# A change to a kernel

A Trainium2 kernel in raw Bass. Each change is traced through the code before it is run; then its result is given, and at the end why.

## The inputs

From the reference program:

~~~python
D_MODEL = 1024
BATCH = 1
SEQ = 1024
DEPTH = 1
D_SSM = 512
SSM_GROUP = 16
N_SSM_GROUPS = D_SSM // SSM_GROUP
SSM_STATE = 64
D_ATTN = D_MODEL - D_SSM
HEAD_DIM = 64
N_Q_HEADS = D_ATTN // HEAD_DIM
N_KV_HEADS = 2
Q_PER_KV = N_Q_HEADS // N_KV_HEADS
KV_DIM = N_KV_HEADS * HEAD_DIM
D_IN = D_SSM + D_ATTN + 2 * KV_DIM
WINDOW = 128
BLOCK = 128
N_BUCKETS = 32
MAX_DISTANCE = 128
D_FF = 2816
CONV_WIDTH = 3
N_MOD = 6
EPS = 1e-6
NEG_INF = -1e30
GRID_W = 64
CTX_LEN = 256
HG_DK = 128
HG_WIDTH = D_MODEL // 2
HG_HEADS = HG_WIDTH // HG_DK
HG_CHUNK = 64
SC_WIDTH = D_MODEL // 4
SC_TAPS = 3
SG_WIDTH = D_MODEL // 4
SG_HEADS = 4
SG_HEAD_DIM = SG_WIDTH // SG_HEADS
SG_CHUNK = 128
MIX_WIDTH = HG_WIDTH + SC_WIDTH + SG_WIDTH
HG_STATE_COLS = 3 * HG_WIDTH
IN_COLS = 5 * HG_WIDTH + 3 * SC_WIDTH + 2 * SG_WIDTH
ALPHA = (2 * DEPTH) ** 0.25
BETA = (8 * DEPTH) ** -0.25
TINY = 1e-30
O_Q = 3 * HG_WIDTH
O_G = 4 * HG_WIDTH
O_SC = 5 * HG_WIDTH
O_SG = O_SC + 3 * SC_WIDTH
def setup_inputs(seed=0):
    out = dict(first_inputs(seed))
    for name, value in second_inputs(seed + 1).items():
        if name != "x":
            out[name + "_2"] = value
    return out
def setup_inputs(seed=0):
    import zlib
    import numpy as np
    out = dict(_drawn_inputs(seed))
    spreads = {}
    factors = {'norm1_w': 3.841,
     'lam_re': 64.0,
     'lam_im': 29.76,
     'log_dt': 35.008,
     'ssm_b_re': 41.672,
     'ssm_b_im': 42.84,
     'ssm_c_re': 43.432,
     'ssm_c_im': 40.272,
     'b_glu': 8.0,
     'q_norm_w': 8.0,
     'k_norm_w': 8.0,
     'sinks': 173.711,
     'out_norm_ssm': 4.94,
     'out_norm_attn': 5.012,
     'norm2_w': 3.887,
     'conv_b': 8.0,
     'ctx_2': 85.911,
     'c_ctx_2': 5.48,
     'hg_norm_g_2': 2.819,
     'sg_ln_g_2': 2.716}
    for name, (base, spread) in spreads.items():
        noise = np.random.default_rng([zlib.crc32(name.encode()), seed]).standard_normal(out[name].shape)
        drawn = base * np.exp(spread * noise) if base else spread * noise
        out[name] = jnp.asarray(drawn.astype(out[name].dtype))
    for name, factor in factors.items():
        out[name] = (out[name] * factor).astype(out[name].dtype)
    return out
~~~

## The kernel

This version passes the check below. Parts that the changes do not touch are left out, as marked.

~~~python
import math
from contextlib import ExitStack
import numpy as np
import concourse.bass as bass
from concourse import mybir
F32 = mybir.dt.float32
BF16 = mybir.dt.bfloat16
I32 = mybir.dt.int32
U32 = mybir.dt.uint32
ALU = mybir.AluOpType
ACT = mybir.ActivationFunctionType
AX = mybir.AxisListType
P = 128
T = 1024
HALF = 512
D = 1024
KD = D // P
EPS = 1e-6
D_SSM, SSM_GROUP, N_GROUPS, SSM_STATE = 512, 16, 32, 64
U_TILES = D_SSM // P
# ... lines 21 to 25 left out
KV_DIM = N_KV * HEAD_DIM
D_IN = D_SSM + D_ATTN + 2 * KV_DIM
# ... lines 28 to 32 left out
FT = D_FF // P
# ... lines 34 to 37 left out
CTX = 256
TT = CTX + T
HG_DK, HG_HEADS, HG_WIDTH = 128, 4, 512
SC_WIDTH, SG_WIDTH, SG_HEADS, SG_HD = 256, 256, 4, 64
IN2 = 5 * HG_WIDTH + 3 * SC_WIDTH + 2 * SG_WIDTH
O_Q, O_G, O_SC = 3 * HG_WIDTH, 4 * HG_WIDTH, 5 * HG_WIDTH
# ... lines 44 to 94 left out
        self.hT = self.sb("hT", [P, 2, KD, TT], BF16)
        self.eps = self.sb("eps", [P, 1])
        self.arena = self.sb("arena", [P, ARENA])
# ... lines 98 to 102 left out
        self.ps = ctx.enter_context(nc.psum_tensor("ps", [P, 8, HALF], F32))
# ... lines 104 to 129 left out
    def ar(self, at, *shape):
        n = int(np.prod(shape))
        assert at + n <= ARENA, (at, n)
        v = self.arena[:, at:at + n]
        names = "abcd"[:len(shape)]
        if len(shape) == 1:
            return v
        return v.rearrange(f"p ({' '.join(names)}) -> p {' '.join(names)}",
                           **{x: s for x, s in zip(names, shape)})
PASSES = ((0, 0), (0, 1), (1, 0))
def split_matmuls(pe, outs, lhs, rhs, n_k, start=True, stop=True, before=None):
    for kt in range(n_k):
        if before is not None:
            before(kt)
        for a, b in PASSES:
            for i, out in enumerate(outs):
                last = pe.matmul(out, lhs(a, kt), rhs(b, kt, i), start=start and kt == 0 and (a, b) == (0, 0),
                                 stop=stop and kt == n_k - 1 and (a, b) == PASSES[-1], skip_group_check=True)
    return last
class WeightStream:
# ... lines 150 to 154 left out
        self.parts = parts
# ... lines 156 to 160 left out
    def load(self, sp, n):
        r = n % self.n_raw
        if n >= self.n_raw:
            sp.wait_ge(self.lo_done, n - self.n_raw + 1)
        w = self.width // len(self.sources[n])
        for i, piece in enumerate(self.sources[n]):
            sp.dma_start(self.raw[:, r, :, i * w:(i + 1) * w], piece).then_inc(self.loaded[r], 16)
    def hi(self, act, n):
        if n >= 2 and self.used is not None:
            act.wait_ge(self.used, n - 1)
        act.wait_ge(self.loaded[n % self.n_raw], self.arrived[n])
        act.activation(self.parts[:, n % 2, 0], self.raw[:, n % self.n_raw], ACT.Copy).then_inc(self.hi_done, 1)
    def lo(self, dve, n):
        dve.wait_ge(self.hi_done, n + 1)
        dve.tensor_tensor(self.parts[:, n % 2, 1], self.raw[:, n % self.n_raw], self.parts[:, n % 2, 0], ALU.subtract)\
           .then_inc(self.lo_done, 1)
    def ready(self, pe, n):
        pe.wait_ge(self.lo_done, n + 1)
    def part(self, n, part, kt):
        return self.parts[:, n % 2, part, kt, :]
def chained(eng, sem, start=0):
# ... lines 182 to 189 left out
def stage_load(k):
# ... lines 191 to 197 left out
    rows_in, made, turned, copied, silu_c, cleared, mod_made, mod_turned, v_ord, exped, subtracted = map(k.sem, (
# ... lines 199 to 212 left out
    for name, n in VECTORS:
        flat, at, done = row_view(name, n), ROW_OF[name], 0
# ... lines 215 to 226 left out
    with nc.Block() as block:
# ... lines 228 to 247 left out
        def _(act):
            for dst, src in loads:
                act.dma_start(dst, src).then_inc(rows_in, 16)
            def squares(first, end):
                for i, n, a, b, t in norm.steps()[first:end]:
                    act.wait_ge(copied, i + 1)
# ... lines 254 to 257 left out
            act.wait_ge(copied, n_units + 2)
# ... lines 259 to 266 left out
        def _(pe):
            pe.wait_ge(made, 4)
            for unit in range(n_units):
                g, f = divmod(unit, KD)
                pe.wait_ge(x_in[g], 16 * 4)
                if unit >= 6:
                    pe.wait_ge(copied, unit - 5)
# ... lines 274 to 283 left out
            pe.wait_ge(copied, n_units - 3)
# ... lines 285 to 292 left out
            pe.sem_inc(norm.summed, 1)
# ... lines 294 to 307 left out
        def _(dve):
            for unit in range(n_units):
                g, f = divmod(unit, KD)
                dve.wait_ge(turned, unit + 1)
                dve.tensor_copy(k.xT[:, f, g * HALF:(g + 1) * HALF], k.ps[:, 2 + unit % 6, :]).then_inc(copied, 1)
            dve.wait_ge(turned, n_units + 1)
            dve.tensor_copy(k.vec[:, 0:min(N_ROWS, 4 * P)], k.ps[:, 0, 0:min(N_ROWS, 4 * P)]).then_inc(copied, 1)
            dve.tensor_copy(k.vec[:, 4 * P:N_ROWS], k.ps[:, 1, 0:N_ROWS - 4 * P]).then_inc(copied, 1)
            dve.wait_ge(copied, n_units + 2)
# ... lines 317 to 327 left out
            dve.sem_inc(norm.used, KD)
# ... lines 329 to 334 left out
class LateModulation:
    def __init__(self, k):
# ... lines 337 to 342 left out
        self.made, self.taken, self.cleared, self.order = map(k.sem, ("late_made", "late_taken", "late_cleared", "late_order"))
# ... lines 344 to 353 left out
    def clear_other(self, dve):
        dve.memset(self.k.ps[:, 6, 0:CTX // 4], 0.0).then_inc(self.cleared, 1)
# ... lines 356 to 385 left out
def scratch_x(k):
    flat = k.xT[:, :, :].rearrange("p k t -> p (k t)")
    def at(start, *shape):
# ... lines 389 to 394 left out
class Norm:
    def __init__(self, k, gain_index, src, dst, tiles, width, shift, weight, scale, centre=False, tokens=T, tmp_at=0,
# ... lines 397 to 399 left out
        self.shift, self.weight, self.scale, self.centre, self.split, self.keep = shift, weight, scale, centre, split, keep
# ... lines 401 to 406 left out
        if centre:
            self.totalled, self.meaned, self.centred = map(k.sem, ("totalled", "meaned", "centred"))
        if scale is not None:
            self.v_ord = k.sem("v_ord")
        if split is None or keep:
            self.final = k.sem("final")
        (self.sqd, self.used, self.summed, self.normed, self.logged, self.rooted, self.hi_done, self.ready) = map(
            k.sem, ("sqd", "used", "summed", "normed", "logged", "rooted", "hi_done", "norm_ready"))
# ... lines 415 to 458 left out
    def act_square(self, act, i, a, b, t):
# ... lines 460 to 463 left out
        if self.dst is None and self.split is not None and i == self.tiles:
            act.wait_ge(self.ready, self.tiles)
# ... lines 466 to 532 left out
    def dve_scale(self, dve, i, n, a, b, t):
        if t == 0:
            dve.wait_ge(self.rooted, n + 1)
        if self.dst is None and t >= 4:
            dve.wait_ge(self.ready, i - 3)
        dve.scalar_tensor_tensor(self.scaled(i, a, b, t), self.centred_src(t)[:, a:b], self.weight(t), self.rstd[:, a:b],
                                 ALU.mult, ALU.mult).then_inc(self.normed, 1)
    def dve_split(self, dve, i, n, a, b, t):
        value, hi, lo = self.scaled(i, a, b, t), self.split(t, 0)[:, a:b], self.split(t, 1)[:, a:b]
# ... lines 542 to 544 left out
        if self.keep or self.shift is None:
            dve.tensor_tensor(lo, value, hi, ALU.subtract).then_inc(self.ready, 1)
        else:
            dve.scalar_tensor_tensor(lo, value, self.shift(t), hi, ALU.add, ALU.subtract).then_inc(self.ready, 1)
# ... lines 549 to 557 left out
    def wait_parts(self, pe, half, t):
        pe.wait_ge(self.ready, half * self.tiles + t + 1)
# ... lines 560 to 586 left out
def stream_units(k, pe, stream, units, rhs, made, read, wait_parts=None):
# ... lines 588 to 608 left out
def views_hT(k):
    flat = k.hT[:, :, :, :].rearrange("p s a b -> p (s a b)").bitcast(F32)
    def at(start, *shape):
# ... lines 612 to 670 left out
        for part in TWO_PI:
# ... lines 672 to 745 left out
def stage_project(k):
# ... lines 747 to 768 left out
    stream = WeightStream(k, [[w_src[:, :, n * P:(n + 1) * P]] for n in range(U_TILES)] + [[w_src[:, :, k_at + KV_DIM:D_IN]]],
                          made_u, A_STREAM, None,
                          parts=k.hT[:, :, :, 0:CTX].rearrange("p s k (r n) -> p r s k n", r=2))
    (loaded, ones_set, bias_made, copied, stored, fetched, mark_set, unmark_made, unmark_taken, ldt_in,
     sel_set, spread, spread_taken, b_in, read, sqd, summed, averaged, logged, rooted, v_ord, root_ready, spread_back, scaled,
     swapped, v_made, zeroed) = map(k.sem, (
# ... lines 775 to 778 left out
    with nc.Block() as block:
        @block.sync
        def _(sp):
# ... lines 782 to 796 left out
            sp.wait_ge(copied, 1)
# ... lines 798 to 832 left out
        def _(pe):
# ... lines 834 to 900 left out
            pe.wait_ge(copied, 1)
# ... lines 902 to 946 left out
        def _(dve):
# ... lines 948 to 964 left out
            dve.tensor_copy(rows[0:N_Q, :], k.ps[0:N_Q, 7, P:P + RB][:, ::-1]).then_inc(copied, 1)
            dve.tensor_copy(k.sink[:, :], k.ps[:, 5, 0:N_Q]).then_inc(spread_taken, 1)
            params.step_sizes(k.ps[:, 5, N_Q:N_Q + S_TILES])
            dve.sem_inc(spread_taken, 1)
# ... lines 969 to 1020 left out
def stage_attention(k):
# ... lines 1022 to 1035 left out
    OUT_PIECES = 12
    (scored, scores_read, maxed, exped, summed, turned, turned_read, mixed, mixed_read, v_ord) = map(
        k.sem, ("scored", "scores_read", "maxed", "exped", "summed", "turned", "turned_read", "mixed", "mixed_read", "v_ord"))
    def keys(n):
        return (0, WINDOW) if n == 0 else ((n - 1) * WINDOW, 2 * WINDOW)
    with nc.Block() as block:
# ... lines 1042 to 1050 left out
        def _(pe):
# ... lines 1052 to 1074 left out
            def mix(i):
# ... lines 1076 to 1102 left out
        def _(act):
# ... lines 1104 to 1111 left out
            for i, (n, g) in enumerate(units):
# ... lines 1113 to 1123 left out
                if i < OUT_PIECES:
                    piece = out_w[:, i * (len_out // OUT_PIECES):(i + 1) * (len_out // OUT_PIECES)]
                    act.activation(piece, k.eps[:, 0:1].to_broadcast((P, len_out // OUT_PIECES)), ACT.Copy, scale=0.0)
        @block.vector
        def _(dve):
            link = chained(dve, v_ord)
            def logits_of(i):
# ... lines 1131 to 1142 left out
                dve.sem_inc(scores_read, 1)
# ... lines 1144 to 1147 left out
                dve.sem_inc(maxed, 1)
# ... lines 1149 to 1192 left out
        self.half = lambda g: slice(64 * g, 64 * g + 64)
# ... lines 1194 to 1197 left out
        half, power, b_bar = self.half, self.params.power, self.params.b_bar
# ... lines 1199 to 1219 left out
def stage_ssm(k):
# ... lines 1221 to 1237 left out
    (c_turned, c_taken, b_turned, b_taken, w_ready, kern_clear, kern_made, kern_taken, kern_ready,
     x_made, rotated, states_ready, y_made, y_taken, v_ord) = map(k.sem, (
# ... lines 1240 to 1246 left out
    half = lambda g: slice(64 * g, 64 * g + 64)
    late_at = lambda q, first, end: range(LATE_ATT + 4 + 5 * q + first, LATE_ATT + 4 + 5 * q + end)
    with nc.Block() as block:
# ... lines 1250 to 1362 left out
        def _(dve):
# ... lines 1364 to 1369 left out
            for first, end, x1, x2 in ((0, STEP - 1, p1, p2), (STEP - 1, STEP, last1, last2)):
# ... lines 1371 to 1379 left out
                dve.sem_inc(w_ready, 1)
# ... lines 1381 to 1426 left out
F_G = 0
F_S = F_G + FT * T
# ... lines 1429 to 1432 left out
class OutProjection:
    def __init__(self, k, name, gate, raw_at, parts_at, banks=6, first_raw=None, first_tile=0, first_slot=0):
# ... lines 1435 to 1441 left out
        self.hi_done, self.lo_done, self.made, self.read = map(k.sem, ("out_hi", "out_lo", "out_made", "out_read"))
    def raw_of(self, n):
        return self.first_raw[:, n] if n < 2 and self.first_raw is not None else self.raw[:, n % 2]
    def load(self, sp, n):
        if n >= (2 if self.first_raw is None else 4):
            sp.wait_ge(self.lo_done, n - 1)
        sp.dma_start(self.raw_of(n), self.src[n]).then_inc(self.loaded[n % 2], 16)
    def sync(self, sp, first=0):
        for n in range(first, KD):
            self.load(sp, n)
    def hi(self, act, n):
        act.wait_ge(self.loaded[n % 2], 16 * (n // 2 + 1))
        act.activation(self.w[:, self.slot(n), 0], self.raw_of(n), ACT.Copy).then_inc(self.hi_done, 1)
    def lo(self, dve, n):
        dve.wait_ge(self.hi_done, n + 1)
        dve.tensor_tensor(self.w[:, self.slot(n), 1], self.raw_of(n), self.w[:, self.slot(n), 0], ALU.subtract).then_inc(self.lo_done, 1)
    def bank(self, half, n):
        return self.k.ps[:, (KD * half + n) % self.banks, :]
    def unit(self, pe, half, n, before=None):
# ... lines 1461 to 1464 left out
        split_matmuls(pe, [self.bank(half, n)], lambda s, kt: self.w[:, self.slot(n), s, self.tile(kt), :],
                      lambda s, kt, _: self.k.hT[:, s, self.tile(kt), half * HALF:(half + 1) * HALF], KD, before=before)\
            .then_inc(self.made, 1)
    def begin_unit(self, pe, n, before):
        pe.wait_ge(self.lo_done, n + 1)
        split_matmuls(pe, [self.bank(0, n)], lambda s, kt: self.w[:, self.slot(n), s, self.tile(kt), :],
                      lambda s, kt, _: self.k.hT[:, s, self.tile(kt), 0:HALF], KD - 1, stop=False, before=before)
    def end_unit(self, pe, n):
        last = KD - 1
        split_matmuls(pe, [self.bank(0, n)], lambda s, _: self.w[:, self.slot(n), s, self.tile(last), :],
                      lambda s, _, i: self.k.hT[:, s, self.tile(last), 0:HALF], 1, start=False).then_inc(self.made, 1)
# ... lines 1476 to 1479 left out
class DownByHalves:
# ... lines 1481 to 1494 left out
        self.loaded, self.hi, self.lo, self.made, self.read, self.first_loaded, self.first_hi_done, self.first_lo_done = map(
            k.sem, ("down_loaded", "down_hi", "down_lo", "down_made", "down_read", "first_loaded", "first_hi", "first_lo"))
# ... lines 1497 to 1503 left out
    def first_hi(self, act, f):
        act.wait_ge(self.first_loaded, 32)
        act.wait_ge(f.made[0], FT // 2 + 1)
        for i, (raw, parts) in enumerate(self.first_splits()):
            if i == 1:
                act.wait_ge(f.done[0], FT // 2 + 1)
            act.activation(parts[:, 0], raw, ACT.Copy).then_inc(self.first_hi_done, 1)
    def first_lo(self, dve):
        for i, (raw, parts) in enumerate(self.first_splits()):
            dve.wait_ge(self.first_hi_done, i + 1)
            dve.tensor_tensor(parts[:, 1], raw, parts[:, 0], ALU.subtract).then_inc(self.first_lo_done, 1)
    def sync(self, sp, ahead_of=None):
# ... lines 1516 to 1529 left out
    def split_hi(self, act, u):
# ... lines 1531 to 1535 left out
        for raw, parts in self.splits(u):
            last = act.activation(parts[0], raw, ACT.Copy)
        last.then_inc(self.hi, 1)
    def split_lo(self, dve, u):
        dve.wait_ge(self.hi, u)
        for raw, parts in self.splits(u):
            last = dve.tensor_tensor(parts[1], raw, parts[0], ALU.subtract)
        last.then_inc(self.lo, 1)
    def part(self, u, s, kt):
        if u % 2:
            return self.w_odd[:, s, kt, :]
        if (u, kt) == (0, FT - 1):
            return self.last_row[:, s, 0, :]
        i = kt >= self.FIRST
        return self.w_even[i][:, s, kt - self.FIRST * i, :]
    def span(self, pe, u, first, end, before=None):
        cols = slice((u // KD) * HALF, (u // KD + 1) * HALF)
        for kt in range(first, end):
# ... lines 1554 to 1571 left out
    def unit(self, pe, u, before=None):
# ... lines 1573 to 1578 left out
    def update(self, dve, u):
        half, n = divmod(u, KD)
        x = self.k.xT[:, n, half * HALF:(half + 1) * HALF]
        dve.wait_ge(self.made, u + 1)
        dve.scalar_tensor_tensor(x, self.bank(u), self.gate(n), x, ALU.mult, ALU.add).then_inc(self.read, 1)
class ShortConvWeights:
# ... lines 1585 to 1591 stand in the diff
        self.loaded = [k.sem(f"short_in{n}") for n in range(len(columns))]
        self.hi_done, self.lo_done = map(k.sem, ("short_hi", "short_lo"))
    def load(self, sp, n):
        sp.dma_start(self.raw[n], self.src[n]).then_inc(self.loaded[n], 16)
    def hi(self, act, n):
        act.wait_ge(self.loaded[n], 16)
        act.activation(self.parts[n][:, 0], self.raw[n], ACT.Copy).then_inc(self.hi_done, 1)
    def lo(self, dve, n):
        dve.wait_ge(self.hi_done, n + 1)
        dve.tensor_tensor(self.parts[n][:, 1], self.raw[n], self.parts[n][:, 0], ALU.subtract).then_inc(self.lo_done, 1)
class Ffn:
    def __init__(self, k, w_name, n_taps, convolve, finish):
# ... lines 1604 to 1606 left out
        self.w = k.ar(F_S, 4 * KD * P).bitcast(BF16).rearrange("p (b s h k n) -> p b s h k n", b=2, s=2, h=2, n=P)
        self.conv = k.ar(F_C, 4, T)
        self.src = k.ins[w_name].rearrange("o (k p) (s j n) -> j s p (o k) n", p=P, s=2, n=P)
        self.loaded, self.hi, self.lo, self.made, self.centre, self.conved, self.acted, self.g_hi, self.done = (
            [k.sem(f"{name}{b}") for b in range(2)] for name in
            ("loaded", "hi", "lo", "made", "centre", "conved", "acted", "g_hi", "done"))
        self.v_ord = k.sem("v_ord")
# ... lines 1614 to 1626 left out
    def pe_begin(self, pe):
        pe.sem_inc(self.made[0], 1)
        pe.sem_inc(self.made[1], 1)
    def part(self, pe, b, half, s, before=None):
        return split_matmuls(pe, [self.k.ps[:, 4 * b + 2 * s + half, :]], lambda part, kt: self.w[:, b, s, part, kt, :],
                             lambda part, kt, _: self.k.hT[:, part, kt, half * HALF:(half + 1) * HALF], KD, before=before)
# ... lines 1633 to 1635 left out
    def pe_first_half(self, pe, wait_parts, after):
        for b in range(2):
            pe.wait_ge(self.lo[b], 1 + b)
            pe.wait_ge(self.done[b], 1)
            for s in range(2):
                self.part(pe, b, 0, s, (lambda kt: wait_parts(pe, 0, kt)) if b == s == 0 else None)
                after(b, s)
    def pe_rest(self, pe, wait_parts):
        for b in range(2):
            for s in range(2):
                last = self.part(pe, b, 1, s, (lambda kt: wait_parts(pe, 1, kt)) if b == s == 0 else None)
# ... lines 1647 to 1656 left out
    def split_hi(self, act, i, b):
        act.wait_ge(self.loaded[b], i * 32 + 32)
        act.wait_ge(self.made[b], i + 1)
        act.activation(self.w[:, b, :, 0], self.raw, ACT.Copy).then_inc(self.hi[b], 1)
# ... lines 1661 to 1671 left out
    def act(self, act, down, split_first=False):
# ... lines 1673 to 1685 left out
    def split_lo(self, dve, i, b):
        dve.wait_ge(self.hi[b], i + 1)
        dve.tensor_tensor(self.w[:, b, :, 1], self.raw, self.w[:, b, :, 0], ALU.subtract).then_inc(self.lo[b], 1)
    def dve_unit(self, dve, i, b, between=None):
        dve.wait_ge(self.centre[b], i + 1)
# ... lines 1691 to 1700 left out
    def dve_begin(self, dve):
        dve.sem_inc(self.done[0], 1)
        dve.sem_inc(self.done[1], 1)
        dve.sem_inc(self.lo[1], 1)
    def dve(self, dve, down, split_first=False):
# ... lines 1706 to 1718 left out
def conv_causal(k, engine, eng, j, c, p, sems):
# ... lines 1720 to 1726 left out
    v_ord, base, conved = sems
    n = 0
    for tap in (1, 0):
        lag = 2 - tap
        for s in range(2):
            if tap == 0:
                eng.wait_ge(v_ord, base + s + 1)
# ... lines 1734 to 1736 left out
            last.then_inc(v_ord, 1)
    eng.wait_ge(v_ord, base + n)
    eng.sem_inc(conved, 1)
# ... lines 1740 to 1744 left out
def conv_grid(k, engine, eng, j, c, p, sems):
# ... lines 1746 to 1750 left out
    v_ord, base, conved = sems
# ... lines 1752 to 1754 left out
    for di in (-1, 0, 1):
        for dj in (-1, 0, 1):
# ... lines 1757 to 1761 left out
            eng.scalar_tensor_tensor(to, src[:, r0 + di:r1 + di, c0 + dj:c1 + dj],
                                     w[:, 3 * (di + 1) + dj + 1, bass.ds(j, 1)], to, ALU.mult, ALU.add).then_inc(v_ord, 1)
            n += 1
            eng.wait_ge(v_ord, base + n)
    eng.sem_inc(conved, 1)
# ... lines 1767 to 1771 left out
B_MIX = 0
B_FREE = KD * T
B_MOD = B_FREE + 4 * T
B_SHORT = B_MOD + KD * T + KD * CTX
# ... lines 1776 to 1783 stand in the diff
    z = k.ar(A_U, U_TILES, T)
    glu_raw, glu_w = glu_weights(k)
    glu_part = lambda s, n: glu_w[:, s, :, n * P:(n + 1) * P]
    gate = k.ar(26 * T, 4, HALF)
    units = [(half, n) for half in range(2) for n in range(U_TILES)]
    columns = lambda half: slice(half * HALF, (half + 1) * HALF)
    z_hi, z_lo, glu_hi, glu_lo, glu_made, gated, z_done = map(
        k.sem, ("z_hi", "z_lo", "glu_hi", "glu_lo", "glu_made", "gated", "z_done"))
    attn = k.attention_norm
    z_norm = Norm(k, None, lambda t: z[:, t, :], lambda t: z[:, t, :], U_TILES, D_SSM, shift=None,
                  weight=lambda t: k.col("out_norm_ssm", t), scale=None, tmp_at=10 * T,
                  split=lambda t, s: k.hT[:, s, t, 0:T], sum_banks=(6, 7))
    out = OutProjection(k, "w_out", lambda n: k.mod1[:, 2, n:n + 1], 8 * T, 14 * T, first_tile=U_TILES, first_slot=2)
    norm = Norm(k, 0, lambda t: k.xT[:, t, :], lambda t: k.ar(0, KD, T)[:, t, :], KD, D,
                shift=lambda t: k.mod1[:, 3, t:t + 1], weight=lambda t: k.gain[:, 0, t:t + 1],
                scale=(k.mod1[:, 4, :], k.col("norm2_w", 0, KD)), tmp_at=F_C, split=lambda t, s: k.hT[:, s, t, 0:T],
                sum_banks=(6, 7))
    f = Ffn(k, "w_up", 4, conv_causal, finish_silu)
    down = DownByHalves(k, "w_down", lambda j: k.mod1[:, 5, j:j + 1])
    ctx_rows, ctx = hT_rows(k)[:, 0:CCH * KD, 0:P], hT_rows(k)[:, 0:KD, CTX // 2:CTX // 2 + CTX]
    ctx_dram = nc.dram_tensor("ctx_parts", (P, 2, KD, CTX), BF16).ap()
    c_norm = Norm(k, 1, lambda t: ctx[:, t, :], None, KD, D, shift=lambda t: k.mod2[:, 0, t, 1:2],
                  weight=lambda t: k.gain[:, 1, t:t + 1], scale=(k.mod2[:, 1, :, 1], None), centre=True, tokens=CTX,
                  split=lambda t, s: k.hT[:, s, t, 0:CTX], sum_banks=(7, 7, 7, 7))
    c_norm.sq = hT_rows(k)[:, KD:KD + 4, CTX // 2:CTX // 2 + CTX]
    c_norm.rstd = hT_rows(k)[:, KD + 4, CTX // 2:CTX // 2 + CTX]
    ctx_in, ctx_turned, ctx_copied, ctx_saved, ctx_back = map(
        k.sem, ("ctx_in", "ctx_turned", "ctx_copied", "ctx_saved", "ctx_back"))
    m_norm = Norm(k, 0, lambda t: k.xT[:, t, :], None, KD, D, shift=lambda t: k.mod2[:, 0, t, 0:1],
                  weight=lambda t: k.gain[:, 0, t:t + 1], scale=(k.mod2[:, 1, :, 0], None), centre=True,
                  tmp_at=F_S + 2 * FT * P, split=lambda t, s: k.hT[:, s, t, CTX:TT], sum_banks=(6, 7, 6, 7))
    n_t = SC_WIDTH // P
    parts = [(part, t) for t in range(n_t) for part in (1, 2)]
    short = ShortConvWeights(k, [O_SC + part * SC_WIDTH + t * P for part, t in parts])
# ... lines 1818 to 1825 stand in the diff
        def _(sp):
            def context(u):
                if u == 4:
                    for c in range(CCH):
                        sp.dma_start(ctx_rows[:, c * KD:(c + 1) * KD, :],
                                     ins["ctx_2"].rearrange("o (t p) (e n) -> p (o t) e n", p=P, n=P)[:, c]).then_inc(ctx_in, 16)
                if u == 10:
                    sp.wait_ge(c_norm.ready, KD)
                    sp.dma_start(ctx_dram, k.hT[:, :, :, 0:CTX]).then_inc(ctx_saved, 16)
            out.load(sp, 0)
            out.load(sp, 1)
            sp.wait_ge(glu_lo, U_TILES)
            sp.dma_start(k.xT[:, :, :], k.x_kept).then_inc(k.x_back, 16)
            out.sync(sp, 2)
            f.sync(sp, down)
# ... lines 1841 to 1848 stand in the diff
            sp.wait_ge(m_norm.centred, 2 * KD)
            sp.dma_start(k.x_kept, k.xT[:, :, :]).then_inc(k.x_saved, 16)
            sp.wait_ge(made, 1)
            sp.dma_start(k.hT[:, :, :, 0:CTX], ctx_dram).then_inc(ctx_back, 16)
            sp.wait_ge(ctx_back, 16)
        @block.tensor
        def _(pe):
# ... lines 1856 to 1891 left out
            for u in range(2, 2 * KD):
# ... lines 1893 to 1909 left out
                down.unit(pe, u, before)
            def short_unit(n, half, before=None):
                return split_matmuls(pe, [k.ps[:, 2 * (n % 4) + half, :]], lambda s, kt: short.parts[n][:, s, kt, :],
                                     lambda s, kt, _: k.hT[:, s, kt, CTX + half * HALF:CTX + (half + 1) * HALF], KD,
                                     before=before)
            m_norm.wait_parts(pe, 0, KD - 1)
            for n in range(4):
# ... lines 1917 to 1921 left out
                pe.wait_ge(short.lo_done, n + 1)
                pe.wait_ge(down.read, min(2 * n + 13, 2 * KD))
                short_unit(n, 0, before)
# ... lines 1925 to 1930 stand in the diff
                half, n = units[i]
                act.wait_ge(glu_made, i + 1)
                if i >= 4:
# ... lines 1934 to 1944 left out
            for half, t in units:
# ... lines 1946 to 1948 left out
                act.activation(k.hT[:, 0, t, columns(half)], z[:, t, columns(half)], ACT.Copy).then_inc(z_hi, 1)
# ... lines 1950 to 1982 left out
            f.act(act, down)
            load_log_and_exp(act)
            for u in range(2, 2 * KD):
                down.split_hi(act, u)
# ... lines 1987 to 1992 left out
                if u == KD + 2:
                    m_norm.act_root(act, 0)
                if u == KD + 3:
# ... lines 1996 to 2003 stand in the diff
            short.hi(act, 2)
            for i, n, a, b, t in squares[4:]:
                m_norm.act_square(act, i, a, b, t)
            short.hi(act, 3)
            m_norm.act_root(act, 1)
            m_norm.act_affine(act, (1,))
            act.wait_ge(gate_loaded, 16)
            act.activation(gate_parts[:, 0], gate_raw, ACT.Copy).then_inc(gate_hi, 1)
            for t in range(n_t):
                act.wait_ge(made, 2 * t + 1)
                act.activation(gate_c[:, t, :], pair(k, 2 * t), ACT.Copy).then_inc(copied, 1)
                act.wait_ge(x_ready, t + 1)
                act.activation(y[:, t, :], x[:, t, :], ACT.Copy, scale=k.col("sc_conv_w_2", n_t + t)).then_inc(centre, 1)
        @block.vector
        def _(dve):
            link = chained(dve, v_ord)
# ... lines 2020 to 2083 left out
            def total(u):
                half, t = divmod(u, KD)
                dve.wait_ge(down.read, u + 1)
# ... lines 2087 to 2094 left out
            for u in range(2 * KD):
# ... lines 2096 to 2099 left out
                if u == 0:
                    down.split_lo(dve, 2)
                elif 2 <= u < last_u:
                    down.split_lo(dve, u + 1)
                if u == KD + 2:
                    m_norm.dve_finish(dve, (0,), range(0, 4))
                if u == KD + 3:
# ... lines 2107 to 2112 stand in the diff
                        dve.tensor_copy(ctx[:, t:t + 2, :], k.ps[:, 4 + t // 2, :].rearrange("p (a b) -> p a b", a=2))\
                           .then_inc(ctx_copied, 1)
                    dve.wait_ge(ctx_copied, 4)
                    for i, h, a, b, t in c_norm.steps((0,)):
# ... lines 2117 to 2119 left out
                if u == 7:
                    c_norm.dve_finish(dve, (0,))
                down.update(dve, u)
# ... lines 2123 to 2139 stand in the diff
                dve.tensor_tensor(x[:, t, :], pair(k, 2 * t + 1), gate_c[:, t, :], ALU.mult).then_inc(x_ready, 1)
                dve.wait_ge(centre, t + 1)
                link(dve.scalar_tensor_tensor(y[:, t, 1:T], x[:, t, 0:T - 1], k.col("sc_conv_w_2", t),
# ... lines 2143 to 2146 left out
        def _(pool):
            pool.wait_ge(norm.ready, 2 * KD)
            pool.memset(k.masks[:, :, :, :], 0.0).then_inc(masked, 1)
            pool.wait_ge(masked, 1)
            n = 1
            for l, m in enumerate(LEVELS):
                for d in range(2):
                    quarter = k.masks[:, d, l, :].rearrange("p (b h r) -> p b h r", h=2, r=m)[:, :, 1 - d, :]
                    pool.memset(quarter, 1.0).then_inc(masked, 1)
                    n += 1
                    pool.wait_ge(masked, n)
                    for base, sign in ((-m * d, 1), (m * d + m - 1, -1)):
                        pool.affine_select(out=quarter, in_=quarter, compare_op=ALU.is_ge, fill=0.0, base=base,
                                           pattern=[[-2 * m * sign, P // (2 * m)], [0, m]],
# ... lines 2161 to 2166 stand in the diff
        self.tile = [HG_HEADS, HG_HEADS + 1, HG_HEADS + 2]
        src = k.ins["w_in_2"].rearrange("o (k p) n -> p (o k) n", p=P)
        self.src = [src[:, :, c:c + P] for c in self.columns]
        self.raw = [scratch_x(k)(2 * i * T, KD, P) for i in range(3)]
        self.parts = [scratch_x(k)((2 * i + 1) * T, KD * P).bitcast(BF16).rearrange("p (s k n) -> p s k n", s=2, k=KD)
                      for i in range(3)]
        self.loaded = [k.sem(f"late_gate_in{i}") for i in range(3)]
        self.hi_done, self.lo_done, self.filled = map(k.sem, ("late_gate_hi", "late_gate_lo", "late_gate_filled"))
    def load(self, sp, i):
        sp.dma_start(self.raw[i], self.src[i]).then_inc(self.loaded[i], 16)
    def hi(self, act, i):
        act.wait_ge(self.loaded[i], 16)
        act.activation(self.parts[i][:, 0], self.raw[i], ACT.Copy).then_inc(self.hi_done, 1)
    def lo(self, dve, i):
        dve.wait_ge(self.hi_done, i + 1)
        dve.tensor_tensor(self.parts[i][:, 1], self.raw[i], self.parts[i][:, 0], ALU.subtract).then_inc(self.lo_done, 1)
def stage_spatial_gate(k):
    nc, ins = k.nc, k.ins
    n_t, nb = SG_WIDTH // P, T // P
    HB, HG = nb // 2, nb // 2 * SG_HEADS
    _, parts = gate_weights(k)
    at = B_MOD
# ... lines 2189 to 2191 left out
    at = B_SHORT
# ... lines 2193 to 2198 left out
    mix = k.ar(B_MIX, KD, T)
    (loaded, v_made, v_taken, prep, prepared, made, u_taken, centred, squared, to_root, rooted, normed, mixed, evacuated, turned,
     v_ord) = map(k.sem, (
# ... lines 2202 to 2205 left out
    stream = k.recurrent_weights = WeightStream(
        k, [[w_src[:, :, s * HG_WIDTH + h * P:s * HG_WIDTH + (h + 1) * P]] for h in range(HG_HEADS) for s in (1, 0, 3, 2, 4)],
        None, B_FREE, B_FREE + KD * P, n_raw=1)
    blocks = lambda x, i: x[:, HB * i:HB * i + HB, :].rearrange("p b n -> p (b n)")
    with nc.Block() as block:
        @block.sync
        def _(sp):
            sp.dma_start(ws, ins["sg_w_2"].rearrange("o g t s -> t (o g) s")).then_inc(loaded, 16)
            sp.dma_start(rows[0:1, 0:SG_WIDTH], ins["sg_ln_g_2"]).then_inc(loaded, 16)
            sp.dma_start(rows[0:1, SG_WIDTH:2 * SG_WIDTH], ins["sg_ln_b_2"]).then_inc(loaded, 16)
            sp.dma_start(rows[0:1, 2 * SG_WIDTH:], ins["sg_b_2"].rearrange("o g t -> o (g t)")).then_inc(loaded, 16)
            for n in range(2):
                stream.load(sp, n)
            sp.wait_ge(k.x_saved, 32)
            for i in range(len(late_gates.columns)):
# ... lines 2221 to 2230 stand in the diff
            for g in range(SG_HEADS):
                last = pe.transpose(k.ps[:, 4, g * P:(g + 1) * P], ws[:, g, :], k.ident[:, :])
            last.then_inc(prep, 1)
            pe.matmul(k.ps[:, 5, :], k.ones[0:1, :], rows[0:1, 0:2 * SG_WIDTH], start=True, stop=True).then_inc(prep, 1)
            for g in range(SG_HEADS):
                last = pe.matmul(k.ps[:, 6, g:g + 1], rows[0:1, 2 * SG_WIDTH + g * P:2 * SG_WIDTH + (g + 1) * P],
# ... lines 2237 to 2239 left out
            split_matmuls(pe, [k.ps[:, half, :] for half in range(2)], lambda s, kt: parts[:, s, kt, 0:P],
                          lambda s, kt, half: k.hT[:, s, kt, CTX + half * HALF:CTX + (half + 1) * HALF], KD)\
# ... lines 2242 to 2249 left out
            pe.wait_ge(u_taken, 1)
            pe.wait_ge(v_taken, 2)
            for i in range(2):
# ... lines 2253 to 2261 stand in the diff
                act.wait_ge(v_made, i + 1)
                act.activation(blocks(v, i), k.ps[:, 2 * i:2 * i + 2, :].rearrange("p b n -> p (b n)"), ACT.Copy)\
                   .then_inc(v_taken, 1)
# ... lines 2265 to 2299 left out
        def _(dve):
            link = chained(dve, v_ord)
            for i in range(2):
# ... lines 2303 to 2316 left out
                for j, op in enumerate((ALU.mult, ALU.add)):
                    link(dve.tensor_tensor(vb, vb, gb[:, j:j + 1, :].to_broadcast((P, HB, SG_WIDTH)), op))
                dve.sem_inc(normed, 1)
                stream.lo(dve, i)
            late_gates.lo(dve, 0)
            for i in range(2):
                half = slice(i * HALF, (i + 1) * HALF)
# ... lines 2324 to 2332 stand in the diff
    at = [B_FREE]
    def take(*shape):
        v = k.ar(at[0], *shape)
        at[0] += int(np.prod(shape))
# ... lines 2337 to 2350 left out
    mix = k.ar(B_MIX, KD, T)
# ... lines 2352 to 2354 left out
    stream = k.recurrent_weights
    Z0, Z1, V0, V1, QUERY, GATE = "z0", "z1", "v0", "v1", "q", "g"
    PIECES = ({Z0: 0, Z1: 0, V0: 1, V1: 1, QUERY: 2}, {Z0: 3, Z1: 3, GATE: 4})
# ... lines 2358 to 2379 left out
    made = [k.sem(f"made{i}") for i in range(3)]
# ... lines 2381 to 2395 left out
    (silu_done, q_scaled, v_done, l_ready, sp_ready, k_raw, lt_ready, k_ready, b_ready, kh_sub, kh_exp, kh_ready,
     kt_done, g_exp, qh_exp, qh_ready, sub_done, exp_done, x_ready, selected, inter_made, o_made, sq_done,
     root_ready, o_free, a_ord, v_ord, states_ready) = map(k.sem, (
# ... lines 2399 to 2407 left out
    with nc.Block() as block:
        @block.sync
        def _(sp):
# ... lines 2411 to 2418 left out
            sp.wait_ge(x_ready, NL * (last_unit + 1))
# ... lines 2420 to 2422 left out
        def _(pe):
# ... lines 2424 to 2447 left out
            def level(n, l):
                pe.wait_ge(x_ready, NL * n + l + 1)
# ... lines 2450 to 2452 left out
            def sum_of_squares(n, h):
# ... lines 2454 to 2456 left out
                for half in range(2):
                    last = pe.matmul(banks(job)[:, half * HALF:(half + 1) * HALF], k.ones[:, :],
                                     root[:, half * HALF:(half + 1) * HALF], start=True, stop=True)
                last.then_inc(made[slot(job)[0]], 1)
            def fill(n):
# ... lines 2462 to 2465 left out
                pe.wait_ge(late_gates.lo_done, i + 1)
                wait_free(pe, job)
                spans = [(b, min(b + HALF, e)) for b in range(a, e, HALF)]
# ... lines 2469 to 2475 stand in the diff
                halves = (range(8), range(8, NCH))
                pe.wait_ge(kh_ready, n + 1)
                for i in range(2):
# ... lines 2479 to 2481 left out
                chunk_job((n, "level", NL), range(T // P), lambda out, c: pe.matmul(
                    out, keys[:, n % 2, CTX + c * P:CTX + (c + 1) * P], q[:, h % 2, c * P:(c + 1) * P],
# ... lines 2484 to 2521 left out
        def _(act):
# ... lines 2523 to 2526 left out
            def signal(job, done):
                s, use = slot(job)
                act.wait_ge(read[s], use + 1)
                act.sem_inc(done, 1)
# ... lines 2531 to 2599 left out
            def tile_parts_hi(i):
                t = out.tile(i)
                act.activation(k.hT[:, 0, t, 0:T], mix[:, t, :], ACT.Copy).then_inc(tile_hi, 1)
# ... lines 2603 to 2654 left out
            act.wait_ge(mix_ready, HG_HEADS)
            tile_parts_hi(KD - 1)
        @block.vector
        def _(dve):
# ... lines 2659 to 2722 left out
            def weigh(n, l):
# ... lines 2724 to 2727 left out
                dve.tensor_tensor(queries_side, queries_side, halves_of(q[:, h % 2, :], LEVELS[l])[1 - d], ALU.mult)\
                   .then_inc(x_ready, 1)
# ... lines 2730 to 2749 left out
            def chain_states(n):
# ... lines 2751 to 2767 left out
                dve.sem_inc(states_ready, 1)
                for i in range(2):
                    dve.sem_inc(read[slot((n, "kv", i))[0]], 1)
            def finish(h):
                dve.wait_ge(root_ready, h + 1)
                link(dve.tensor_tensor(root, o_ps, root, ALU.mult))
                dve.sem_inc(o_free, 1)
# ... lines 2775 to 2777 left out
            def take_fill(n):
# ... lines 2779 to 2786 left out
                dve.sem_inc(late_gates.filled, 1)
# ... lines 2788 to 2798 left out
            for n, (h, d) in enumerate(units):
# ... lines 2800 to 2838 left out
                dve.sem_inc(selected, 1)
# ... lines 2840 to 2845 left out
            def tile_parts_lo(i):
                t = out.tile(i)
                dve.wait_ge(tile_hi, i + 1)
                dve.tensor_tensor(k.hT[:, 1, t, 0:T], mix[:, t, :], k.hT[:, 0, t, 0:T], ALU.subtract).then_inc(tile_lo, 1)
# ... lines 2850 to 2855 left out
def stage_mix2_ffn2_store(k):
    nc, ins = k.nc, k.ins
    mix = k.ar(B_MIX, KD, T)
    parts = lambda s, t: k.hT[:, s, t, 0:T]
# ... lines 2860 to 2865 left out
    l_norm = Norm(k, 1, lambda t: k.xT[:, t, :], None, KD, D, shift=None, weight=lambda t: k.col("ln1_g_2", t), scale=None,
                  centre=True, tmp_at=20 * T, sum_banks=(6, 5, 6, 5), eps=eps2)
# ... lines 2868 to 2872 left out
    down = DownByHalves(k, "ffn_down_2", lambda n: gates[:, 1, n:n + 1], second_banks=2)
    at = F_S + 2 * FT * P
# ... lines 2875 to 2878 left out
     rooted, row_made, affine_in, v_ord) = map(
# ... lines 2880 to 2882 left out
    last_u = 2 * KD - 1
# ... lines 2884 to 2888 left out
    with nc.Block() as block:
        @block.sync
        def _(sp):
# ... lines 2892 to 2898 left out
            for half in range(2):
                for t in range(4):
                    sp.wait_ge(row_made, 4 * half + t + 1)
                    at = half * HALF + t * P
                    sp.dma_start(k.out[0, at:at + P, :].rearrange("a (c w) -> a c w", c=4), rows[:, t]).then_inc(stored[half], 16)
# ... lines 2904 to 2906 left out
        def _(pe):
# ... lines 2908 to 2949 left out
            def turn(half, t, tiles):
                at = half * HALF + t * P
# ... lines 2952 to 2956 left out
            for u in range(2, 2 * KD):
                def before(kt):
                    if KD <= u < KD + 4 and kt == 5:
                        t = u - KD
                        pe.wait_ge(down.read, KD)
# ... lines 2962 to 2964 left out
                    if u == KD + 5 and kt == 5:
                        pe.wait_ge(down.read, KD + 4)
# ... lines 2967 to 2970 left out
                    if u == last_u and kt == 10:
                        pe.wait_ge(down.read, last_u)
# ... lines 2973 to 2976 left out
            pe.wait_ge(down.read, 2 * KD)
# ... lines 2978 to 3016 left out
        def _(dve):
# ... lines 3018 to 3040 left out
            def normed_and_centred(half, between=lambda: None):
                at = columns(half)
# ... lines 3043 to 3161 left out
~~~

## The check

Each version is built for the chip and then run in the instruction-level simulator with its race detector on. The run must end, and the outputs must be finite and agree with the reference within bounds. A version can fail by a data race, a semaphore race, a deadlock, NaN or inf, wrong values, a read of memory that it has not written, or a refusal by the build. The simulator fills memory that was never written with NaN and refuses most reads of bytes that still belong to an earlier tile.

## Change 1, to the kernel above

~~~diff
--- before.py
+++ after.py
@@ -1585,7 +1585,7 @@
     def __init__(self, k, columns):
         src = k.ins["w_in_2"].rearrange("o (k p) n -> p (o k) n", p=P)
         self.src = [src[:, :, c:c + P] for c in columns]
-        at = [None] + [i * 2 * KD * P for i in (0, 1, 3)]
+        at = [None, F_S, 2 * KD * P, 6 * KD * P]
         self.raw = [hT_rows(k)[:, 0:KD, 0:P]] + [k.ar(a, KD, P) for a in at[1:]]
         self.parts = [k.hT[:, 1, :, 0:2 * P].rearrange("p k (s n) -> p s k n", s=2)] + \
                      [k.ar(a + KD * P, KD * P).bitcast(BF16).rearrange("p (s k n) -> p s k n", s=2, k=KD) for a in at[1:]]
@@ -1776,8 +1776,9 @@
 B_CTX = B_MOD + KD * T
 LN_TINY = math.log(TINY)
 GATE_COLS = 2 * SG_WIDTH - P
+EARLY_VALUES = 2
 def gate_weights(k):
-    return (k.ar(F_S, KD, GATE_COLS),
+    return (k.ar(F_S + 2 * KD * P, KD, GATE_COLS),
             k.ar(B_MOD + 6 * T, KD * GATE_COLS).bitcast(BF16).rearrange("p (s k n) -> p s k n", s=2, k=KD))
 def stage_mix_ffn1_short_conv(k):
     nc, ins = k.nc, k.ins
@@ -1818,8 +1819,8 @@
     gate_raw, gate_parts = gate_weights(k)
     gate_c, x = (k.ar(B_MOD + i * n_t * T, n_t, T) for i in range(2))
     y = k.ar(B_MIX, KD, T)[:, HG_HEADS:HG_HEADS + n_t, :]
-    gate_loaded, gate_hi, made, copied, x_ready, centre, v_ord, masked = map(
-        k.sem, ("gate_loaded", "gate_hi", "made", "copied", "x_ready", "centre", "v_ord", "masked"))
+    gate_loaded, gate_hi, gate_lo, made, copied, x_ready, centre, v_ord, masked = map(
+        k.sem, ("gate_loaded", "gate_hi", "gate_lo", "made", "copied", "x_ready", "centre", "v_ord", "masked"))
     last_u = 2 * KD - 1
     with nc.Block() as block:
         @block.sync
@@ -1841,8 +1842,10 @@
             down.sync(sp, context)
             sp.wait_ge(ctx_saved, 16)
             short.load(sp, 0)
+            sp.wait_ge(down.made, last_u)
+            short.load(sp, 1)
             sp.wait_ge(down.made, 2 * KD)
-            for n in range(1, len(parts)):
+            for n in range(2, len(parts)):
                 short.load(sp, n)
             sp.dma_start(gate_raw, ins["w_in_2"].rearrange("o (k p) n -> p (o k) n", p=P)[:, :, O_SG + P:IN2])\
               .then_inc(gate_loaded, 16)
@@ -1925,6 +1928,10 @@
             pe.wait_ge(m_norm.rooted, 2)
             for n in range(4):
                 short_unit(n, 1, (lambda kt: m_norm.wait_parts(pe, 1, kt)) if n == 0 else None).then_inc(made, 1)
+            pe.wait_ge(gate_lo, 1)
+            pe.wait_ge(copied, 1)
+            for b in range(EARLY_VALUES):
+                gate_values(k, pe, gate_parts, b)
         @block.scalar
         def _(act):
             def sigmoid(i):
@@ -1996,8 +2003,8 @@
                     m_norm.act_affine(act, (0,), range(0, 4))
                 if u == KD + 4:
                     m_norm.act_affine(act, (0,), range(4, KD))
-            short.hi(act, 0)
-            short.hi(act, 1)
+            for n in range(3):
+                short.hi(act, n)
             squares = m_norm.steps((1,))
             for i, n, a, b, t in squares[:4]:
                 m_norm.act_square(act, i, a, b, t)
@@ -2107,6 +2114,7 @@
                     m_norm.dve_finish(dve, (0,), range(4, KD))
                 if u == last_u:
                     short.lo(dve, 0)
+                    short.lo(dve, 1)
                 if u == 5:
                     dve.wait_ge(ctx_turned, 1)
                     for t in range(0, KD, 2):
@@ -2123,17 +2131,16 @@
                 total(u)
             steps = m_norm.steps((1,))
             centre_tiles(steps[:4])
-            short.lo(dve, 1)
+            short.lo(dve, 2)
             i, n, a, b, t = steps[3]
             m_norm.dve_add(dve, i, a, b, t)
             centre_tiles(steps[4:])
             i, n, a, b, t = steps[-1]
             m_norm.dve_add(dve, i, a, b, t)
-            short.lo(dve, 2)
             short.lo(dve, 3)
             m_norm.dve_finish(dve, (1,))
             dve.wait_ge(gate_hi, 1)
-            dve.tensor_tensor(gate_parts[:, 1], gate_raw, gate_parts[:, 0], ALU.subtract)
+            dve.tensor_tensor(gate_parts[:, 1], gate_raw, gate_parts[:, 0], ALU.subtract).then_inc(gate_lo, 1)
             for t in range(n_t):
                 dve.wait_ge(copied, t + 1)
                 dve.wait_ge(made, 2 * t + 2)
@@ -2161,6 +2168,14 @@
                                            channel_multiplier=sign).then_inc(masked, 1)
                         n += 1
                         pool.wait_ge(masked, n)
+def gate_values(k, pe, parts, b):
+    return split_matmuls(pe, [k.ps[:, b // 2, (b % 2) * SG_WIDTH:(b % 2 + 1) * SG_WIDTH]],
+                         lambda s, kt: k.hT[:, s, kt, CTX + b * P:CTX + (b + 1) * P],
+                         lambda s, kt, i: parts[:, s, kt, P:GATE_COLS], KD)
+def first_front(k, pe, stream):
+    stream.ready(pe, 0)
+    split_matmuls(pe, [k.ps[:, half, :] for half in range(2)], lambda s, kt: stream.part(0, s, kt),
+                  lambda s, kt, half: k.hT[:, s, kt, half * HALF:(half + 1) * HALF], KD)
 class LateGates:
     def __init__(self, k):
         self.columns = [O_SC, O_SC + P, O_SG]
@@ -2221,10 +2236,8 @@
                 late_gates.load(sp, i)
         @block.tensor
         def _(pe):
-            for b in range(nb):
-                last = split_matmuls(pe, [k.ps[:, b // 2, (b % 2) * SG_WIDTH:(b % 2 + 1) * SG_WIDTH]],
-                                     lambda s, kt: k.hT[:, s, kt, CTX + b * P:CTX + (b + 1) * P],
-                                     lambda s, kt, i: parts[:, s, kt, P:GATE_COLS], KD)
+            for b in range(EARLY_VALUES, nb):
+                last = gate_values(k, pe, parts, b)
                 if b % HB == HB - 1:
                     last.then_inc(v_made, 1)
             pe.wait_ge(loaded, 4 * 16)
@@ -2253,9 +2266,10 @@
                 pe.wait_ge(evacuated, SG_HEADS * (i + 1))
                 for t in range(n_t):
                     for b in range(HB):
-                        last = pe.transpose(k.ps[:, 2 * t + i, b * P:(b + 1) * P],
+                        last = pe.transpose(k.ps[:, 4 + 2 * i + t, b * P:(b + 1) * P],
                                             rows_mixed[:, HB * i + b, t * P:(t + 1) * P], k.ident[:, :])
                     last.then_inc(turned, 1)
+            first_front(k, pe, stream)
         @block.scalar
         def _(act):
             def take_v(i):
@@ -2324,9 +2338,9 @@
                 for t in range(n_t):
                     dve.wait_ge(turned, n_t * i + t + 1)
                     if t == 0:
-                        dve.tensor_copy(mix[:, HG_HEADS + 2, half], k.ps[:, i, :])
+                        dve.tensor_copy(mix[:, HG_HEADS + 2, half], k.ps[:, 4 + 2 * i, :])
                     else:
-                        dve.tensor_tensor(mix[:, HG_HEADS + 3, half], k.ps[:, 2 + i, :], u[:, half], ALU.mult)
+                        dve.tensor_tensor(mix[:, HG_HEADS + 3, half], k.ps[:, 5 + 2 * i, :], u[:, half], ALU.mult)
                 late_gates.lo(dve, 1 + i)
 def stage_hgrn(k):
     nc, ins = k.nc, k.ins
@@ -2469,7 +2483,8 @@
                 split_matmuls(pe, [banks(job)[:, b - a:c - a] for b, c in spans], lambda s, kt: late_gates.parts[i][:, s, kt, :],
                               lambda s, kt, j: k.hT[:, s, kt, CTX + spans[j][0]:CTX + spans[j][1]], KD)\
                     .then_inc(made[slot(job)[0]], 1)
-            for piece in PIECES[0]:
+            pe.sem_inc(made[0], 1)
+            for piece in (Z1, V0, V1, QUERY):
                 front(0, piece)
             fill(-1)
             for n, (h, d) in enumerate(units):
~~~

### Trace

1. The hunks, in order.
 - `ShortConvWeights`: `raw[1]`/`parts[1]` move from arena 0 to `F_S`; slots 2 and 3 stay at 2·KD·P and 6·KD·P.
 - `gate_weights`: `gate_raw` moves from `F_S` to `F_S + 2*KD*P`; `EARLY_VALUES = 2` is new.
 - Short-conv stage semaphores: `gate_lo` is added.
 - SP: `short.load(sp, 1)` after `down.made >= 15`; loads 2, 3 and the gate load after 16.
 - PE: after the short units, waits on `gate_lo` and `copied`, then `gate_values` for b = 0, 1 (bank 0).
 - ACT: `short.hi` 0 and 1 become a loop over 0, 1, 2.
 - DVE: `short.lo(1)` moves to `u == last_u`; `short.lo(2)` moves to the place of lo(1); the old lo(2) goes; the gate subtract increments `gate_lo`.
 - New helpers `gate_values` and `first_front`.
 - Gate stage PE: values from b = 2; transposes go to bank 4 + 2i + t; `first_front` at the end writes banks 0 and 1.
 - Gate stage DVE: reads follow to banks 4 + 2i and 5 + 2i.
 - hgrn PE: `pe.sem_inc(made[0], 1)` replaces the Z0 front.

2. Arena addresses. KD·P = 1024, T = 1024, F_S = 22·1024 = 22528. Slot 1 is 22528..24576. `gate_raw` is 8·384 = 3072 words, 24576..27648. The temporary of `m_norm` starts at 22528 + 2·22·128 = 28160. Slots 2 and 3 are 2048..4096 and 6144..8192. `y` is 4096..6144, `gate_parts` is 18T..21T, `gate_c` and `x` are 12T..16T. The new addresses are disjoint from one another and from these.

3. Does the DMA into slot 1 overwrite something that down unit 15 still needs? It waits `down.made >= 15`, so unit 14, an even unit using `w_even`, is finished. Unit 15 reads `w_odd`, and `split_lo(15)` reads a raw buffer. Whether those lie at 22528..24576 is in omitted lines, so this stays open.

4. ACT, at the `short.hi` hunk. The old side of the hunk starts at line 1996 and has 8 lines, ending with `m_norm.act_square(act, i, a, b, t)` at 2003. The next printed line, outside every hunk, is `short.hi(act, 2)`, followed by `for i, n, a, b, t in squares[4:]`. Is it removed anywhere? The next hunk starts at 2107, so it survives. The new ACT order is:
 - hi(0), hi(1), hi(2): `hi_done` = 1, 2, 3;
 - squares[:4];
 - hi(2) again: `hi_done` = 4;
 - squares[4:];
 - hi(3): `hi_done` = 5.

5. The second hi(2) waits only `self.loaded[2] >= 16`, met already, and rewrites `self.parts[2][:, 0]` from `raw[2]`. The bytes are the same as before, but it is a write. Who reads them? DVE `short.lo(dve, 2)` waits `hi_done >= 3`, met by the first hi(2), and reads `parts[2][:, 0]`. PE `short_unit(2, 0)` and `short_unit(2, 1)` wait `short.lo_done >= 3` and read `parts[2][:, s, kt, :]` for s = 0.

6. Does something order lo(2) before the second hi(2)? DVE runs `centre_tiles(steps[:4])`, then `short.lo(dve, 2)`, then the `dve_add` of `steps[3]`. ACT has squares[:4] in between; these need the centred tiles, which DVE produces before lo(2). The four squares therefore imply that the centring is done, not that lo(2) is done. The internals of `act_square` are partly omitted, but the `dve_add` of `steps[3]` comes after lo(2), and the printed second hi(2) has no wait on `lo_done`. No printed edge goes from DVE's lo(2) to ACT's rewrite.

7. Does something order the PE reads before it? `short_unit(2, 0)` can start only after lo(2), with `lo_done` at 3. ACT does not wait for PE's `made` until `act.wait_ge(made, 2 * t + 1)`, after `m_norm.act_root(act, 1)` and after the second hi(2). `short_unit(2, 1)` comes after `pe.wait_ge(m_norm.rooted, 2)`, beyond the rewrite in time, but `short_unit(2, 0)` is on neither side of it. The Trainium skill's architecture page states that the engines run in parallel and synchronise only through semaphores, so queue positions on ACT, DVE and PE give no order. ACT's write races with reads on DVE and PE.

8. The count also shifts for slot 3. `short.lo(dve, 3)` waits `hi_done >= 4`. In the old order 4 meant that hi(3) was complete; now the duplicate hi(2) gives 4 and hi(3) gives 5. DVE may subtract `parts[3][:, 0]` while ACT is writing it or before ACT has written it. Is this closed by the add before lo(3)? `m_norm.dve_add` for `steps[-1]` needs the last square, which ACT issues just before hi(3), so that add leaves hi(3) uncovered. lo(3) can therefore use old bytes or a half-written hi part. This is a second unordered pair. All increments of `hi_done` are ACT's own in queue order, so it is a miscount giving a data hazard rather than two engines competing on a semaphore.

9. Could the changed waits deadlock first? At u = 15 DVE waits `hi_done >= 2`. ACT's hi(1) needs the load after `down.made >= 15`, which PE gives with unit 14, before DVE's update(15). The first hi(2) needs `down.made >= 16`, from unit 15. Among the printed waits no cycle is seen; the hook in unit 15 is partly omitted.

10. Early gate values. Bank 0 held half 0 of short unit 0. ACT reads `pair(k, 0)` and then increments `copied`, so `pe.wait_ge(copied, 1)` covers it, and `gate_lo` covers the low part. DVE increments `gate_lo` before it waits for `copied` or `made`, so this wait closes. Blocks 0 and 1 fill columns 0..511 of bank 0, matching the later stage, whose first `v_made` at b = 3 follows them.

11. Gate stage banks. `first_front` writes 0 and 1; `u_taken` and `v_taken` have been waited on, and the transposes have moved to 4..7. Whether the mixed values of i = 1 occupy 4 or 5 while i = 0 is turned is in omitted lines. `stream.ready(pe, 0)` is met by `stream.lo(dve, 0)`. The bank and token range of Z0 in hgrn are omitted too; the signal for slot 0 is replaced by one `sem_inc`.

12. Weighing. The surviving `short.hi(act, 2)` at old line 2004 makes a second write of `parts[2][:, 0]` with nothing ordering it against lo(2) and `short_unit(2, 0)`, and lets lo(3) pass before hi(3). The first pair is missing its edge on every schedule and is met first. Wrong values could follow only from the slot 3 hazard, later. The open layout questions of steps 3 and 11 rank below. The forecast is a data race in the short-conv stage, which the race detector reports.

Verdict before the run: it fails with a data race (chance of passing: 4 in 100).

### Result

The version failed with a data race.

~~~text
RaceCondition: Single-core race (core 0)
WRITE(arena) without proper synchronization with prior op READ(arena) which is DVE instruction #1029, but this WRITE is only synchronized with DVE instructions through #1027.
Prior Instruction I-9129 : DVE TensorTensor wait:S[short_hi_208]>=3 out=[dt.bfloat16@arena_set+7168:[[62976, 128], [1, 1024]]] in=[dt.float32@arena_set+2048:[[31488, 128], [1, 1024]], dt.bfloat16@arena_set+6144:[[62976, 128], [1, 1024]]] op=AluOpType.subtract  update:S[short_lo_209]++1
Current Instruction I-8361 : ACT Activation wait:S[short_in2_206]>=16 out=[dt.bfloat16@arena_set+6144:[[62976, 128], [1, 1024]]] in=[dt.float32@arena_set+2048:[[31488, 128], [1, 1024]], 0, 1, 0] func=ActivationFunctionType.Copy  update:S[short_hi_208]++1
~~~

## Trying a fix

Steps 4 to 6 found it. ACT I-8361 is the surviving `short.hi(act, 2)`, rewriting `parts[2][:, 0]` at bf16 +6144; DVE I-9129, waiting `short_hi` >= 3, is `short.lo(dve, 2)` reading it. Removing that duplicate also restores the count in step 8.

~~~diff
--- before.py
+++ after.py
@@ -2009,5 +2009,4 @@
             for i, n, a, b, t in squares[:4]:
                 m_norm.act_square(act, i, a, b, t)
-            short.hi(act, 2)
             for i, n, a, b, t in squares[4:]:
                 m_norm.act_square(act, i, a, b, t)
~~~

Each slot now gets one `hi`, so `hi_done` 3 means slot 2 and 4 means slot 3, as `lo` expects, and no later write meets the reads of slot 2. The early `hi(2)` needs only its load, so no cycle appears. The remaining risk is a fault the race hid: the `F_S` slot loaded beside down unit 15, or the new banks in the gate stage and the moved Z0 front, which rest partly on omitted lines. Chance of passing: 88 in 100.

The patched version passed the check.

It was not run on a chip. The one deleted line cures the fault: it removes the second write and adds no wait, so no overlap or part of the change is given up. The pass also answers, for the simulator, the forecast's doubts about the `F_S` slot, the gate stage banks and the Z0 front; no run tested those hunks alone.

## Why change 1 failed

A write to a buffer must be ordered after the reads of it that another engine issued earlier, by a wait that covers them directly or through other waits; the rule is from the code and the message. Before the change, slot 2 had one `hi`, so `lo`'s wait for `hi_done` at 3 put its read after the only write, and a count of 4 meant hi(3).

On a chip (not run), the reported pair alone rewrites identical bytes, since `raw[2]` is unchanged. The early count can still give slot 3 a wrong low part. The Trainium skill's architecture page says engines synchronise only through semaphores, so harm is possible.

The trace in hindsight. Steps 4 to 6 decided it, and they hold. Step 8's second fault follows from the code and was not reported; it is absent from the patched version. The passing run settles, for the simulator, the doubts of step 3 (slot 1 against down unit 15), step 9 (the partly omitted hook) and step 11 (mixed values in banks 4 and 5, and the replaced Z0 front). All three rested on left-out lines.

To carry over. When calls are gathered into a loop or moved earlier on one queue, check that each old call outside the hunks is gone. A duplicate can rewrite its buffer after the readers' wait has been met, and it advances any shared counter that later slots wait on.
